# A change to a kernel

A Trainium2 kernel in Tile. Each change is traced through the code before it is run; then its result is given, and at the end why.

## The inputs

From the reference program:

~~~python
D_MODEL = 2048
BATCH = 1
SEQ = 256
DEPTH = 1
CTX_LEN = 256
GRID_W = 64
RW_HEAD = 64
RW_WIDTH = D_MODEL // 2
RW_HEADS = RW_WIDTH // RW_HEAD
DECAY_LORA = 64
AAA_LORA = 64
CONV_W = 3
GN_EPS = 64e-5
MLA_HEADS = 8
QK_NOPE = 128
QK_ROPE = 64
QK_DIM = QK_NOPE + QK_ROPE
V_HEAD = 128
MLA_WIDTH = MLA_HEADS * V_HEAD
Q_LORA = 512
KV_LORA = 256
ROPE_BASE = 10000.0
Q_BLOCK = 128
EPS = 1e-6
IN_WIDTHS = (3 * RW_WIDTH,
             RW_WIDTH,
             2 * DECAY_LORA,
             2 * AAA_LORA,
             Q_LORA,
             KV_LORA,
             QK_ROPE,
             MLA_WIDTH,
             2 * D_MODEL)
IN_WIDTH = sum(IN_WIDTHS)
kernel_name = "hybrid_rwkv7_mla_prefix_dit_block"
f32 = jnp.float32
_drawn_inputs = setup_inputs
def setup_inputs(seed: int = 0) -> dict:
    key = jax.random.key(seed)
    ks = iter(jax.random.split(key, 32))
    nrm = lambda shape, s: jax.random.normal(next(ks), shape, f32) * s
    D = D_MODEL
    conv_centre = jnp.array([0.0, 1.0, 0.0], f32)[None, :, None]
    return {
        "x": nrm((BATCH, SEQ, D), 1.0),
        "c": nrm((BATCH, D), 1.0),
        "ctx": nrm((BATCH, CTX_LEN, D), 1.0),
        "c_ctx": nrm((D,), 1.0),
        "norm_w": 1.0 + nrm((DEPTH, D), 0.05),
        "w_mod": nrm((DEPTH, D, 3 * D), 0.5 * D ** -0.5),
        "b_mod": nrm((DEPTH, 3 * D), 0.01),
        "w_in": nrm((DEPTH, D, IN_WIDTH), D ** -0.5),
        "conv_rkv": conv_centre + nrm((DEPTH, CONV_W, 3 * RW_WIDTH), 0.2),
        "w0": jax.random.uniform(next(ks), (DEPTH, 2, RW_WIDTH), f32, -4.0, 1.0),
        "w_decay_up": nrm((DEPTH, 2, DECAY_LORA, RW_WIDTH), 0.1 * DECAY_LORA ** -0.5),
        "a0": nrm((DEPTH, 2, RW_WIDTH), 0.5),
        "w_a_up": nrm((DEPTH, 2, AAA_LORA, RW_WIDTH), 0.5 * AAA_LORA ** -0.5),
        "k_k": 0.85 + nrm((DEPTH, RW_WIDTH), 0.05),
        "k_a": 1.0 + nrm((DEPTH, RW_WIDTH), 0.05),
        "r_k": nrm((DEPTH, RW_HEADS, RW_HEAD), 0.1),
        "ln_x_w": 1.0 + nrm((DEPTH, RW_WIDTH), 0.05),
        "ln_x_b": nrm((DEPTH, RW_WIDTH), 0.01),
        "q_norm_w": 1.0 + nrm((DEPTH, Q_LORA), 0.05),
        "w_uq": nrm((DEPTH, Q_LORA, MLA_HEADS * QK_DIM), Q_LORA ** -0.5),
        "kv_norm_w": 1.0 + nrm((DEPTH, KV_LORA), 0.05),
        "w_ukv": nrm((DEPTH, KV_LORA, MLA_HEADS * (QK_NOPE + V_HEAD)), KV_LORA ** -0.5),
        "q_gain": 1.0 + nrm((DEPTH, QK_DIM), 0.05),
        "k_gain": 1.0 + nrm((DEPTH, QK_DIM), 0.05),
        "w_branch_rwkv": nrm((DEPTH, RW_WIDTH, D), RW_WIDTH ** -0.5),
        "w_branch_mla": nrm((DEPTH, MLA_WIDTH, D), MLA_WIDTH ** -0.5),
        "w_out": nrm((DEPTH, D, D), D ** -0.5),
    }
def setup_inputs(seed=0):
    import zlib
    import numpy as np
    out = dict(_drawn_inputs(seed))
    spreads = {}
    factors = {'c_ctx': 2.721,
     'norm_w': 3.056,
     'b_mod': 6.903,
     'w_decay_up': 64.0,
     'k_k': 200.0,
     'k_a': 5.99,
     'ln_x_w': 189.801,
     'ln_x_b': 200.0,
     'q_norm_w': 33.243,
     'w_uq': 6.361,
     'kv_norm_w': 34.882,
     'q_gain': 34.015,
     'k_gain': 34.458}
    for name, (base, spread) in spreads.items():
        noise = np.random.default_rng([zlib.crc32(name.encode()), seed]).standard_normal(out[name].shape)
        drawn = base * np.exp(spread * noise) if base else spread * noise
        out[name] = __import__('jax').numpy.asarray(drawn.astype(out[name].dtype))
    for name, factor in factors.items():
        out[name] = (out[name] * factor).astype(out[name].dtype)
    return out
~~~

## The kernel

This version passes the check below. Parts that the changes do not touch are left out, as marked.

~~~python
import math
from contextlib import ExitStack
import concourse.bass as bass
import concourse.tile as tile
from concourse import mybir
from concourse._compat import with_exitstack
F32 = mybir.dt.float32
F32R = mybir.dt.float32r
I32 = mybir.dt.int32
AF = mybir.ActivationFunctionType
ALU = mybir.AluOpType
AX = mybir.AxisListType
P = 128
D = 2048
KT = D // P
T = 256
TT = 2 * T
NPAIR = 8
CH = 64
NCK = TT // CH
NU = NCK
C0 = math.exp(-0.5)
MAGIC = float(0x5F3759DF)
QK_SCALE = 192.0 ** -0.5
_CW = [("ident", 128), ("ones", 128), ("tri", 130), ("mq", 128), ("mr", 128),
# ... lines 26 to 33 left out
_VW = [("norm", 16), ("bsh", 16), ("bsc", 16), ("bg", 16), ("cr", 24), ("ck", 24), ("cv", 24),
       ("a0", 16), ("kk", 8), ("ka", 8), ("rk", 8), ("lnw", 8), ("lnb", 8),
       ("qn", 4), ("kvn", 2), ("qg", 1), ("kg", 1), ("c", 32)]
VO = {}
_o = 0
for _n, _w in _VW:
    VO[_n] = (_o, _w)
    _o += _w
NVEC = _o
# ... lines 43 to 52 stand in the diff
    tc: tile.TileContext,
    xcT: bass.AP,
    xn: bass.AP,
    consts: bass.AP,
    vecs: bass.AP,
    gains: bass.AP,
    w_mod_ss: bass.AP,
# ... lines 60 to 67 stand in the diff
    w_ukv: bass.AP,
    w_br: bass.AP,
    w_out: bass.AP,
    out: bass.AP,
):
    nc = tc.nc
    V, S, E = nc.vector, nc.scalar, nc.tensor
    PSUM = bass.MemoryType.PSUM
    cst = ctx.enter_context(tc.tile_pool(name="cst", bufs=1))
    wp = ctx.enter_context(tc.tile_pool(name="wp", bufs=2))
    dram = ctx.enter_context(tc.tile_pool(name="dram", bufs=2, space=bass.MemoryType.DRAM))
    def dump(name, ap):
        if name in DBG:
            nc.sync.dma_start(DBG[name], ap)
# ... lines 82 to 85 left out
    def con(name):
        o, w = CO[name]
        return cc[:, o:o + w]
    def vec(name, i, n=1):
        o, w = VO[name]
        return vv[:, o + i:o + i + n]
    ident = con("ident")
    dv = cst.tile([P, 48], F32, name="dv")
    ha0, hka, oka = dv[:, 0:16], dv[:, 16:24], dv[:, 24:32]
    V.tensor_scalar(ha0, vec("a0", 0, 16), 0.5, None, ALU.mult)
    V.tensor_scalar(hka, vec("ka", 0, 8), 0.5, None, ALU.mult)
    V.tensor_scalar(oka, vec("ka", 0, 8), -0.5, 1.0, ALU.mult, ALU.add)
    hmh = cst.tile([P, KT, TT], F32R, name="hmh")
    hml = cst.tile([P, KT, TT], F32R, name="hml")
# ... lines 100 to 103 left out
    def rsqrt(pool, out_ap, x, n, tag="rs"):
        y = pool.tile([P, n], F32, name="rs_y", tag=tag + "_y")
        z = pool.tile([P, n], F32, name="rs_z", tag=tag + "_z")
        V.tensor_scalar(z.bitcast(I32), x.bitcast(I32), 1, None, ALU.arith_shift_right)
        V.tensor_scalar(y.bitcast(I32), z.bitcast(I32), -1.0, MAGIC, ALU.mult, ALU.add)
        for i in range(3):
            V.scalar_tensor_tensor(z, y, -0.5, y, ALU.mult, ALU.mult)
            V.tensor_tensor(z, z, x, ALU.mult)
            V.scalar_tensor_tensor(out_ap if i == 2 else y, z, 1.5, y, ALU.add, ALU.mult)
    def split(src, n, hi, lo):
        S.copy(hi, src)
        V.tensor_tensor(lo, src, hi.bitcast(F32), ALU.subtract)
    def weights(src, n):
        w = wp.tile([P, n], F32, name="w", tag="w", bufs=NW)
        nc.sync.dma_start(w, src)
        for i in range(2):
            h = wp.tile([P, n // 2], F32R, name="wh", tag="wh", bufs=NSP)
            l = wp.tile([P, n // 2], F32R, name="wl", tag="wl", bufs=NSP)
            with tc.high_priority(HP):
                split(w[:, n // 2 * i:n // 2 * i + n // 2], n // 2, h, l)
            yield h, l
    def mm3(ps, ah, al, bh, bl, start, stop):
        E.matmul(ps, lhsT=ah, rhs=bh, start=start, stop=False)
        E.matmul(ps, lhsT=ah, rhs=bl, start=False, stop=False)
        E.matmul(ps, lhsT=al, rhs=bh, start=False, stop=stop)
    def conv(dst, ps, taps, j, n):
        S.activation(dst, ps, AF.Copy, scale=vec(taps, 8 + j))
# ... lines 131 to 137 left out
    with tc.tile_pool(name="p1", bufs=2) as p1, tc.tile_pool(name="pp1", bufs=1, space=PSUM) as pp1:
# ... lines 139 to 142 left out
        st = p1.tile([P, 32], F32, name="st", bufs=1)
        S.activation(st, cv2, AF.Tanh, scale=0.5)
# ... lines 145 to 148 left out
        for k in range(KT):
            sq = p1.tile([P, TT], F32, name="sq", tag="sq")
# ... lines 151 to 173 left out
        acc = [pp1.tile([P, TT], F32, name=f"a{i}") for i in range(6)]
        for k in range(KT):
# ... lines 176 to 199 left out
            for i in range(6):
                cs = slice(128 * (i % 3), 128 * (i % 3) + 128)
                wh, wl = wk_[i // 3]
# ... lines 203 to 217 left out
    pp = ctx.enter_context(tc.tile_pool(name="pp", bufs=2, space=PSUM))
    def proj_g(tile_i, n):
        ps = pp.tile([P, 512], F32, name="acc", tag="acc", bufs=2)
        for q in range(2):
            for i, (wh, wl) in enumerate(weights(w_proj[tile_i, q], 1024)):
                for k in range(4):
                    cs = slice(128 * k, 128 * k + 128)
                    kk = 8 * q + 4 * i + k
                    mm3(ps[:, 0:n], wh[:, cs], wl[:, cs], hmh[:, kk, 0:n], hml[:, kk, 0:n], kk == 0, kk == KT - 1)
                    if n > T or k % 2:
                        yield
        return ps[:, 0:n]
    def whole(g):
        while True:
            try:
                next(g)
            except StopIteration as e:
                return e.value
    def proj(tile_i, n):
        return whole(proj_g(tile_i, n))
    gT = cst.tile([P, KT], F32, name="gT")
    def gate_g(j):
        pm = pp.tile([P, 512], F32, name="acc", tag="acc", bufs=2)
        for q in range(2):
            wg = wp.tile([P, 8, P], F32, name="w", tag="w", bufs=NW)
# ... lines 243 to 245 left out
                E.matmul(pm[32 * g:32 * g + 32, 0:P], lhsT=ssil[:, 8 * q + k], rhs=wg[:, k],
                         start=q == 0 and k < 4, stop=q == 1 and k >= 4, tile_position=(0, 32 * g))
            yield
        part = wp.tile([P, P], F32, name="gpart", bufs=1)
        S.copy(part, pm[:, 0:P])
        E.matmul(pm[:, 256:258], lhsT=part, rhs=con("sel2"), start=True, stop=True)
        V.tensor_scalar(gT[:, j:j + 1], pm[:, 256:257], vec("bg", j), None, ALU.add)
# ... lines 253 to 261 stand in the diff
    orwd = dr1.tile([P, 8, T], F32, name="orwd")
    with tc.tile_pool(name="rw", bufs=1) as rw:
        WTs = []
        for i in range(2):
            WTs.append(rw.tile([P, 2, NU, CH], F32, name=f"WT{i}"))
            V.memset(WTs[i], 0.0)
        def mask(n):
            return con(n).rearrange("p (d t) -> p d t", d=2)
        mq, mr, z16, z32 = mask("mq"), mask("mr"), mask("z16"), mask("z32")
        hss = [slice(0, 64), slice(64, 128)]
        def t2(name):
            return rw.tile([P, 512], F32, name=name, tag="t2", bufs=3)
        def t1(name):
            return rw.tile([P, 256], F32, name=name, tag="t1", bufs=1)
        def t3(name):
            return rw.tile([P, 512], F32, name=name, tag="t3", bufs=3)
        def f1(name):
            return rw.tile([P, 256], F32, name=name, tag="f1", bufs=2)
        def wk():
            return pp.tile([P, 512], F32, name="wk", tag="wk", bufs=2)
        def lvp():
            return pp.tile([P, 512], F32, name="lv", tag="lv", bufs=2)
        def chp():
            return pp.tile([P, 512], F32, name="chp", tag="ch", bufs=2)
# ... lines 286 to 289 left out
        ES = 264
        def ecols(t, o0, o1):
            st = ES + o1 - o0
# ... lines 293 to 305 left out
        def bg_z(p):
            gz = rw.tile([P, T], F32, name="gz", bufs=2)
            ps = yield from proj_g(8 + p, T)
            silu_gate(gz, ps, rw.tile([P, T], F32, name="gzt"))
            gzs[p] = gz
        def unit_keys(p):
            ck, cv = ckv[p]
            sq = t2("sq")
# ... lines 314 to 327 left out
            kk = rw.tile([P, TT], F32, name="kk")
            V.scalar_tensor_tensor(kk, ck, vec("kk", p), ps, ALU.mult, ALU.mult)
            kks[p] = kk
        def front(h):
# ... lines 332 to 336 left out
            kk, cr = kks[p], crs.get(p)
            t0 = 0 if lat else T
            WT = WTs[lat]
            ts = slice(t0, t0 + T)
# ... lines 341 to 358 left out
            th, km = t2("th"), t2("km")
# ... lines 360 to 387 left out
            for g in range(2):
                hs = hss[g]
                for d in range(2):
                    V.scalar_tensor_tensor(BK5[hs, d, :, g], v4(th)[hs, d], 0.5, En3[d][hs, :, ex[1 - d]], ALU.mult, ALU.mult)
# ... lines 392 to 394 left out
            AQ = rw.tile([P, 2, 8, CH], F32, name="AQ", bufs=2)
            AQd = AQ.rearrange("p h (d c) t -> p h d c t", d=2)
            AR = rw.tile([P, 2, 2, 4, CH], F32, name="AR") if lat else None
            nb = 4 // na
            for cp in range(na):
                for g in range(2):
                    ps = wk()
                    pv = ps.rearrange("p (d c a t) -> p d c a t", d=2, c=nb, a=na)
                    for d in range(2):
                        for c in range(nb):
                            E.matmul(pv[:, d, c], lhsT=BK[hss[g], 4 * d + nb * cp + c].rearrange("p a t -> p (a t)"),
                                     rhs=Q[hss[g], d, nb * cp + c], start=True, stop=True)
                    cs = slice(nb * cp, nb * cp + nb)
                    V.tensor_tensor(AQd[:, g, :, cs], pv[:, :, :, 0], mq.unsqueeze(2).to_broadcast([P, 2, nb, CH]), ALU.mult)
                    if lat:
                        V.tensor_tensor(AR[:, g, :, cs], pv[:, :, :, 1], mr.unsqueeze(2).to_broadcast([P, 2, nb, CH]), ALU.mult)
                    yield
            dl = dram.tile([8, 8, 16, 16], F32, name="dl", tag="dl")
            for g in range(2):
                for b in range(4):
                    r0 = 64 * g + 16 * b
# ... lines 416 to 437 stand in the diff
            for g in range(2):
                for b in range(4):
                    r0 = 64 * g + 16 * b
                    nc.sync.dma_start(WTu[r0:r0 + 16, :, 16 * b:16 * b + 16],
                                      dw[:, :, 4 * g + b].rearrange("w u r c -> r (w u) c"))
            rho = rw.tile([P, 10], F32, name="rho", bufs=2)
            V.tensor_tensor(rho[:, 0:3], Ep3[0][:, 0:3, 64], En3[0][:, 1:4, 0], ALU.mult)
# ... lines 445 to 451 left out
            if lat:
                kms = t1("kms")
                V.tensor_tensor(kms, km[:, 0:T], km[:, T:TT], ALU.add)
                V.scalar_tensor_tensor(kms, cr, vec("rk", p), kms, ALU.mult, ALU.mult)
                ps = wk()
                E.matmul(ps[:, 0:T], lhsT=con("bones"), rhs=kms, start=True, stop=True)
                bon = rw.tile([P, T], F32, name="bon", bufs=2)
                V.tensor_tensor(bon, cv[:, 0:T], ps[:, 0:T], ALU.mult)
                bons[p] = bon
                yield
            UV = rw.tile([P, 2, 8, CH], F32, name="UV", bufs=2)
            ps = wk()
            for i in range(2):
                E.transpose(ps[:, 128 * i:128 * i + 128], cv[:, t0 + 128 * i:t0 + 128 * i + 128], ident)
            pv = ps[:, 0:T].rearrange("p (c x) -> p c x", x=128)
            UV6 = UV.rearrange("p h (d c two) t -> p h d c two t", d=2, two=2)
            for g in range(2):
                dst = hss[1 - g]
# ... lines 470 to 485 left out
        def back(h):
            p, lat = h // 2, h % 2
            Q, AQ, AR, UV, BKT, rho = halves.pop(h)
            WT = WTs[lat]
# ... lines 490 to 528 left out
            if lat:
                Y = rw.tile([P, 8, CH], F32, name="Y")
                Ml = rw.tile([P, P], F32, name="Mn", tag="Mn", bufs=2)
                for d in range(2):
                    cs = slice(64 * d, 64 * d + 64)
                    V.tensor_scalar(Ml[:, cs], M[:, cs], rho[:, 8 + d:9 + d], None, ALU.mult)
                M = Ml
            for s in range(4):
                us = [s, 7 - s]
# ... lines 538 to 541 left out
                if M is not None and not last:
                    Mr = rw.tile([P, P], F32, name="Mr")
                    for d in range(2):
                        cs = slice(64 * d, 64 * d + 64)
# ... lines 546 to 549 left out
                else:
                    px = chp()
                    for d in range(2):
                        cs = slice(64 * d, 64 * d + 64)
# ... lines 554 to 558 left out
                for d in range(2):
                    cs = slice(64 * d, 64 * d + 64)
# ... lines 561 to 569 left out
                if not last:
                    pm = chp()
                    for d in range(2):
                        cs = slice(64 * d, 64 * d + 64)
# ... lines 574 to 576 left out
                    for d in range(2):
                        cs = slice(64 * d, 64 * d + 64)
# ... lines 579 to 583 left out
                if lat:
                    py = chp()
                    for d in range(2):
                        cs = slice(64 * d, 64 * d + 64)
# ... lines 588 to 599 left out
            V.tensor_tensor(y.rearrange("p (c t) -> p c t", t=CH), Y[:, 0:4], Y[:, 4:8], ALU.add)
            ps = chp()
            E.matmul(ps[:, 0:T], lhsT=con("bones"), rhs=y, start=True, stop=True)
            V.scalar_tensor_tensor(y, ps[:, 0:T], -1.0 / CH, y, ALU.mult, ALU.add)
            ysq = f1("ysq")
            S.activation(ysq, y, AF.Square)
            yield
            ps = chp()
            for i in range(2):
                E.matmul(ps[:, 2 * i:2 * i + 2], lhsT=ysq[:, 128 * i:128 * i + 128], rhs=con("hmean"), start=True, stop=True)
            va = rw.tile([P, 4], F32, name="va")
            V.tensor_scalar(va, ps[:, 0:4], 64e-5, None, ALU.add)
            rv = rw.tile([P, 4], F32, name="rv")
            rsqrt(rw, rv, va, 4, "rf")
            rvb = f1("rvb")
            V.tensor_copy(rvb.rearrange("p (a c) -> p a c", c=CH), rv.unsqueeze(2).to_broadcast([P, 4, CH]))
            yield
            ps = chp()
            for i in range(2):
                E.transpose(ps[:, 128 * i:128 * i + 128], rvb[:, 128 * i:128 * i + 128], ident)
            V.tensor_tensor(y, y, ps[:, 0:T], ALU.mult)
            V.tensor_scalar(y, y, vec("lnw", p), vec("lnb", p), ALU.mult, ALU.add)
            V.tensor_tensor(y, y, bons[p], ALU.add)
            V.scalar_tensor_tensor(y, gzs[p], 0.5, y, ALU.mult, ALU.mult)
            nc.sync.dma_start(orwd[:, p], y)
            yield
# ... lines 626 to 632 stand in the diff
                        yield from bg_k(p + 1)
                    yield from bg_r(p + 1)
# ... lines 635 to 652 stand in the diff
            if h < 2 * NPAIR:
                while p not in ckv or (h % 2 and p not in crs):
                    next(bg)
            f = front(h) if h < 2 * NPAIR else None
            b = back(h - 1) if h else None
            while f is not None or b is not None:
                b = run(b)
                f = run(f, FPB)
                due += BGU
# ... lines 662 to 678 stand in the diff
            return pp.tile([P, 512], F32, name="lv", tag="lv", bufs=2)
        def sco():
            return pp.tile([P, 512], F32, name="chp", tag="ch", bufs=2)
        def rope(dst, src, i, nh):
            s4 = src.rearrange("p n (h a f) -> p n h a f", h=2, a=2)
            d4 = dst.rearrange("p n (h a f) -> p n h a f", h=2, a=2)
            tm = ml.tile([P, 2, 2, 2, 16], F32, name="ropet", tag="ropet")
            c_, s_ = cos3[:, i], sin3[:, i]
            for n in range(nh):
                for a in range(2):
                    V.tensor_tensor(tm[:, n, :, a], s4[:, n, :, 1 - a], s_, ALU.mult)
                    V.tensor_tensor(d4[:, n, :, a], s4[:, n, :, a], c_, ALU.mult)
                V.tensor_tensor(d4[:, n, :, 0], d4[:, n, :, 0], tm[:, n, :, 0], ALU.subtract)
# ... lines 692 to 757 stand in the diff
                for j, (wh, wl) in enumerate(weights(w_uq[hp, q], 768)):
                    k = 2 * q + j
# ... lines 760 to 789 stand in the diff
            qg = ml.tile([P, 2, 2, 64], F32, name="qgt", bufs=1)
            pt = wk()
            for i in range(2):
                for h in range(2):
                    E.transpose(pt[:, 256 * h + 128 * i:256 * h + 128 * i + 128], qf[:, i, h, 0:128], ident)
# ... lines 795 to 826 stand in the diff
                    E.matmul(psc, lhsT=qT[:, h, ts], rhs=kT[:, h], start=True, stop=False)
                    E.matmul(psc, lhsT=qrT[hs, ts], rhs=krT[hs], start=False, stop=True)
                    sc = rq[:, 2 * i + h:2 * i + h + 1]
# ... lines 830 to 866 stand in the diff
        tm = []
        for b in range(2):
            th = mg.tile([P, T], F32, name=f"gth{b}")
            nc.sync.dma_start(th, thd[16 * b + j])
            ps = pp.tile([P, 512], F32, name="chp", tag="ch", bufs=2)
            for i, (wh, wl) in enumerate(weights(w_br[b, j], 1024)):
                for k in range(4):
                    cs = slice(128 * k, 128 * k + 128)
                    mm3(ps[:, 0:T], wh[:, cs], wl[:, cs], obh[b][:, 4 * i + k], obl[b][:, 4 * i + k], i + k == 0, i * 4 + k == 7)
            t = mg.tile([P, T], F32, name=f"gt{b}")
            V.scalar_tensor_tensor(t, th, 1.0, ps[:, 0:T], ALU.add, ALU.mult)
            tm.append(t)
        V.tensor_tensor(tm[0], tm[0], tm[1], ALU.add)
        V.tensor_scalar(tm[0], tm[0], 0.5, None, ALU.mult)
        split(tm[0], T, mh[:, j], ml_[:, j])
    for cb in range(4):
        cs = slice(512 * cb, 512 * cb + 512)
        pg = pp.tile([P, 512], F32, name="wk", tag="wk", bufs=2)
        for j in range(4):
            dg = mg.tile([P, P], F32, name="dg")
            V.tensor_scalar(dg, ident, gT[:, 4 * cb + j:4 * cb + j + 1], None, ALU.mult)
            E.matmul(pg[:, 128 * j:128 * j + 128], lhsT=con("ones"), rhs=dg, start=True, stop=True)
        gx = mg.tile([P, 512], F32, name="gx", bufs=1)
        S.copy(gx, pg)
        tg = ("ch", "lv")[cb % 2]
        po = [pp.tile([P, 512], F32, name=tg, tag=tg, bufs=2) for i in range(2)]
        for q in range(8):
            for jj, (wh, wl) in enumerate(weights(w_out[cb, q], 1024)):
                k = 2 * q + jj
                for i in range(2):
                    ts = slice(128 * i, 128 * i + 128)
# ... lines 898 to 905 left out
def _constants():
# ... lines 907 to 916 left out
    S, Tq = s[:, None], s[None, :]
    two = lambda a, b: np.tile(np.concatenate([a, b], 1).astype(f), (2, 1))
# ... lines 919 to 935 left out
    return np.concatenate([c[n].reshape(P, w) for n, w in _CW], 1)
def _layout(i):
    import numpy as np
    g = {k: np.asarray(v) for k, v in i.items()}
    ca = np.ascontiguousarray
    def ptile(v):
        return v.reshape(-1, P).T
    a = {}
    xc = np.concatenate([g["x"][0], g["ctx"][0]], 0)
    a["xcT"] = ca(xc.T.reshape(KT, P, TT).transpose(1, 0, 2))
    a["xn"] = ca(g["x"][0])
    a["consts"] = _constants()
    bm, cv = g["b_mod"][0], g["conv_rkv"][0]
    v = {
        "norm": ptile(g["norm_w"][0]), "bsh": ptile(bm[:D]), "bsc": ptile(bm[D:2 * D]), "bg": ptile(bm[2 * D:]),
        "cr": np.concatenate([ptile(cv[t, :1024]) for t in range(3)], 1),
        "ck": np.concatenate([ptile(cv[t, 1024:2048]) for t in range(3)], 1),
        "cv": np.concatenate([ptile(cv[t, 2048:]) for t in range(3)], 1),
        "a0": np.concatenate([ptile(g["a0"][0, d]) for d in range(2)], 1),
        "kk": ptile(g["k_k"][0]), "ka": ptile(g["k_a"][0]), "rk": ptile(g["r_k"][0].reshape(-1)),
        "lnw": ptile(g["ln_x_w"][0]), "lnb": ptile(g["ln_x_b"][0]),
        "qn": ptile(g["q_norm_w"][0]), "kvn": ptile(g["kv_norm_w"][0]),
        "qg": ptile(g["q_gain"][0, :P]), "kg": ptile(g["k_gain"][0, :P]),
        "c": np.stack([ptile(g["c"][0]), ptile(g["c_ctx"])], 2).reshape(P, 32),
    }
    a["vecs"] = ca(np.concatenate([v[n].reshape(P, w) for n, w in _VW], 1))
    a["gains"] = ca(np.broadcast_to(np.concatenate([g["q_gain"][0, P:], g["k_gain"][0, P:]])[None], (P, 128)))
    wm = g["w_mod"][0].reshape(KT, P, 3, D)
    ss = wm[:, :, :2].reshape(KT, P, 2, KT, P)
    a["w_mod_ss"] = ca(ss.transpose(3, 1, 0, 2, 4).reshape(KT, P, KT, 256))
    a["w_mod_g"] = ca(wm[:, :, 2].reshape(2, 8, P, KT, P).transpose(3, 0, 2, 1, 4).reshape(KT, 2, P, 1024))
    w = g["w_in"][0]
# ... lines 968 to 981 stand in the diff
    for d in range(2):
        au[d, :, d] = g["w_a_up"][0, d]
    a["aup"] = ca(au.reshape(P, 2, 8, P).transpose(2, 0, 1, 3))
    a["w_uq"] = ca(g["w_uq"][0].reshape(2, 2, P, 4, 384).transpose(3, 0, 2, 1, 4).reshape(4, 2, P, 768))
    a["w_ukv"] = ca(g["w_ukv"][0].reshape(2, P, 4, 512).transpose(2, 1, 0, 3).reshape(4, P, 1024))
    br = np.stack([g["w_branch_rwkv"][0], g["w_branch_mla"][0]])
    a["w_br"] = ca(br.reshape(2, 8, P, KT, P).transpose(0, 3, 2, 1, 4).reshape(2, KT, P, 1024))
# ... lines 989 to 995 stand in the diff
    import concourse.tile as _tile
    from concourse import mybir as _mybir
    from concourse.bass_utils import run_bass_kernel_spmd as _run
    nc = _bacc.Bacc("TRN2", target_bir_lowering=False, num_devices=1)
    laid = _layout(inputs)
    arrays, args = {}, []
    for name in _INS:
        a = laid[name]
        arrays[f"in_{name}"] = a
        args.append(nc.dram_tensor(f"in_{name}", a.shape, _mybir.dt.from_np(a.dtype), kind="ExternalInput").ap())
    args.append(nc.dram_tensor("out_0", (T, D), F32, kind="ExternalOutput").ap())
# ... lines 1007 to 1009 left out
    return _np.asarray(r.results[0]["out_0"]).reshape(1, T, D)
~~~

## The check

Each version is built for the chip and then run in the instruction-level simulator with its race detector on. The run must end, and the outputs must be finite and agree with the reference within bounds. A version can fail by a data race, a semaphore race, a deadlock, NaN or inf, wrong values, a read of memory that it has not written, or a refusal by the build. The simulator fills memory that was never written with NaN and refuses most reads of bytes that still belong to an earlier tile. Tile gives a tile its slot at its first write; tiles of one tag take their slots in the order in which the code first writes them, while other ready work may be reordered; a deadlock over slots is found when the kernel is built. The race detector takes semaphore waits and drains, with what follows from them, as order. Queue order serves between TensorE's matmuls and transposes, except in the row-tile case below; on another engine it does not order a compute instruction's write after an earlier compute instruction's read, whatever the distance. It also counts as data races, when nothing orders them, two engines on one PSUM bank and 32-partition quadrant, reads included; two matmuls from different row tiles of one tiling mode into one bank and quadrant; and two Pool instructions in which different Q7 cores both read or both write the same 16 partitions, the cores being counted from each operand's start partition. A wait on an engine's compute instruction covers its earlier compute instructions. Most reads of SBUF or PSUM bytes last written under another tensor's name are refused, padding included.

## Change 1, to the kernel above

~~~diff
--- before.py
+++ after.py
@@ -43,10 +43,13 @@
 DBG = {}
 NSP = 3
 NW = 3
-MGN = [8, 4, 4, 4, 4, 4, 4, 0]
+MGN = [5, 3, 3, 3, 3, 3, 3, 8]
 BGU = 1.7
+BGM = 0.8
+M1 = 20
 FPB = 1
 HP = 500
+HS = 1
 @with_exitstack
 def hybrid_block(
     ctx: ExitStack,
@@ -60,8 +63,7 @@
     w_mod_g: bass.AP,
     w_first: bass.AP,
     w_proj: bass.AP,
-    w_kvd: bass.AP,
-    w_qd: bass.AP,
+    w_kr: bass.AP,
     wup: bass.AP,
     aup: bass.AP,
     w_uq: bass.AP,
@@ -253,9 +255,49 @@
     dr1 = ctx.enter_context(tc.tile_pool(name="dr1", bufs=1, space=bass.MemoryType.DRAM))
     thd = dr1.tile([2 * KT, P, T], F32, name="thd")
     def merge_gate_g(i):
+        ps = yield from proj_g(40 + i, T)
         th = wp.tile([P, T], F32, name="th", tag="th", bufs=2)
-        S.activation(th, (yield from proj_g(40 + i, T)), AF.Tanh, scale=0.5)
+        S.activation(th, ps, AF.Tanh, scale=0.5)
         nc.sync.dma_start(thd[i], th)
+    zmd = dr1.tile([8, P, T], F32, name="zmd")
+    kvd = dr1.tile([P, 2, TT], F32, name="kvd")
+    qdd = dr1.tile([P, 4, T], F32, name="qdd")
+    krd = dr1.tile([64, TT], F32, name="krd")
+    def zm_g(i):
+        ps = yield from proj_g(16 + i, T)
+        th = wp.tile([P, T], F32, name="th", tag="th", bufs=2)
+        S.activation(th, ps, AF.Tanh, scale=0.5)
+        V.scalar_tensor_tensor(th, th, 1.0, ps, ALU.add, ALU.mult)
+        nc.sync.dma_start(zmd[i], th)
+        done.add(("zm", i))
+    done = set()
+    def spill(dst, ps):
+        th = wp.tile([P, T], F32, name="th", tag="th", bufs=2)
+        t = th[0:dst.shape[0]]
+        S.copy(t, ps)
+        nc.sync.dma_start(dst, t)
+    def kv_g(i):
+        ps = yield from proj_g(76 + i, TT)
+        for j in range(2):
+            spill(kvd[:, i, T * j:T * j + T], ps[:, T * j:T * j + T])
+    def q_g(i):
+        spill(qdd[:, i], (yield from proj_g(72 + i, T)))
+        done.add(("q", i))
+    def kr_g():
+        ps = pp.tile([P, 512], F32, name="acc", tag="acc", bufs=2)
+        for i, (wh, wl) in enumerate(weights(w_kr, 1024)):
+            for k in range(8):
+                cs = slice(64 * k, 64 * k + 64)
+                kk = 8 * i + k
+                mm3(ps[0:64], wh[:, cs], wl[:, cs], hmh[:, kk], hml[:, kk], kk == 0, kk == KT - 1)
+                yield
+        for j in range(2):
+            spill(krd[:, T * j:T * j + T], ps[0:64, T * j:T * j + T])
+    def run(g, n=1):
+        for _ in range(n):
+            if g is not None and next(g, "end") == "end":
+                return None
+        return g
     def silu_gate(dst, ps, tmp):
         S.activation(tmp, ps, AF.Tanh, scale=0.5)
         V.scalar_tensor_tensor(dst, tmp, 1.0, ps, ALU.add, ALU.mult)
@@ -416,22 +458,23 @@
                     nc.sync.dma_start(dl[:, 4 * g + b].rearrange("u r c -> r u c"), AQ[r0:r0 + 16, g, :, 16 * b:16 * b + 16])
             ln = rw.tile([64, 16, 16], F32, name="ln", tag="ln")
             nc.sync.dma_start(ln.rearrange("p r c -> p (r c)"), dl.rearrange("u h r c -> (u h) (r c)"))
-            X = rw.tile([64, 16, 16], F32, name="X")
-            V.tensor_copy(X[0:32], ln[0:32])
-            V.tensor_copy(X[32:64], ln[32:64].rearrange("p r c -> p c r"))
-            pr = rw.tile([64, 16, 16], F32, name="pr", tag="ln")
-            for k in range(14, 0, -1):
-                m = 15 - k
-                V.tensor_tensor(pr[:, 0:k, 0:m], X[:, 0:k, k:k + 1].to_broadcast([64, k, m]),
-                                X[:, k, k + 1:16].unsqueeze(1).to_broadcast([64, k, m]), ALU.mult)
-                V.tensor_tensor(X[:, 0:k, k + 1:16], X[:, 0:k, k + 1:16], pr[:, 0:k, 0:m], ALU.add)
-            V.memset(X.rearrange("p r c -> p (r c)")[:, 0:256:17], 1.0)
-            wt = rw.tile([64, 2, 16, 16], F32, name="wt")
-            XT = X.rearrange("p r c -> p c r")
-            S.copy(wt[0:32, 0], X[0:32])
-            S.copy(wt[0:32, 1], XT[0:32])
-            S.copy(wt[32:64, 1], X[32:64])
-            S.copy(wt[32:64, 0], XT[32:64])
+            with tc.high_priority(HS):
+                X = rw.tile([64, 16, 16], F32, name="X")
+                V.tensor_copy(X[0:32], ln[0:32])
+                V.tensor_copy(X[32:64], ln[32:64].rearrange("p r c -> p c r"))
+                pr = rw.tile([64, 16, 16], F32, name="pr", tag="ln")
+                for k in range(14, 0, -1):
+                    m = 15 - k
+                    V.tensor_tensor(pr[:, 0:k, 0:m], X[:, 0:k, k:k + 1].to_broadcast([64, k, m]),
+                                    X[:, k, k + 1:16].unsqueeze(1).to_broadcast([64, k, m]), ALU.mult)
+                    V.tensor_tensor(X[:, 0:k, k + 1:16], X[:, 0:k, k + 1:16], pr[:, 0:k, 0:m], ALU.add)
+                V.memset(X.rearrange("p r c -> p (r c)")[:, 0:256:17], 1.0)
+                wt = rw.tile([64, 2, 16, 16], F32, name="wt")
+                XT = X.rearrange("p r c -> p c r")
+                S.copy(wt[0:32, 0], X[0:32])
+                S.copy(wt[0:32, 1], XT[0:32])
+                S.copy(wt[32:64, 1], X[32:64])
+                S.copy(wt[32:64, 0], XT[32:64])
             dw = dram.tile([2, 8, 8, 16, 16], F32, name="dw", tag="dw")
             nc.sync.dma_start(dw.rearrange("w u h r c -> (u h) w (r c)"), wt.rearrange("p w r c -> p w (r c)"))
             WTu = WT.rearrange("p w u t -> p (w u) t")
@@ -626,7 +669,6 @@
         def background():
             yield from bg_r(0)
             yield from bg_z(0)
-            m = 0
             for p in range(NPAIR):
                 if p + 1 < NPAIR:
                     if p + 1 not in ckv:
@@ -635,18 +677,14 @@
                     yield from bg_z(p + 1)
                 yield from gate_g(2 * p)
                 yield from gate_g(2 * p + 1)
-                for i in range(MGN[p]):
-                    yield from merge_gate_g(m)
-                    m += 1
-            while m < 2 * KT:
-                yield from merge_gate_g(m)
-                m += 1
+                for _ in range(MGN[p]):
+                    if extra:
+                        yield from extra.pop(0)
+            while extra:
+                yield from extra.pop(0)
+        extra = [merge_gate_g(i) for i in range(M1)] + [kv_g(i) for i in range(2)] + [kr_g()] + \
+            [q_g(i) for i in range(4)] + [zm_g(i) for i in range(8)] + [merge_gate_g(i) for i in range(M1, 2 * KT)]
         bg = background()
-        def run(g, n=1):
-            for _ in range(n):
-                if g is not None and next(g, "end") == "end":
-                    return None
-            return g
         due = 0.0
         for h in range(2 * NPAIR + 1):
             p = h // 2
@@ -662,17 +700,19 @@
                 while due >= 1:
                     due -= 1
                     next(bg, None)
-        for _ in bg:
-            pass
+        while ("q", 3) not in done:
+            next(bg)
     cvs.close()
     late = ctx.enter_context(tc.tile_pool(name="late", bufs=1))
-    oml = late.tile([P, 8, T], F32, name="oml")
+    obh = {1: late.tile([P, 8, T], F32R, name="obh1")}
+    obl = {1: late.tile([P, 8, T], F32R, name="obl1")}
     with tc.tile_pool(name="ml", bufs=2) as ml:
         gb = ml.tile([P, 128], F32, name="gb", bufs=1)
         nc.sync.dma_start(gb, gains)
         qgr, kgr = gb[:, 0:64], gb[:, 64:128]
         cos3 = con("cos").rearrange("p (i h f) -> p i h f", i=2, h=2)
         sin3 = con("sin").rearrange("p (i h f) -> p i h f", i=2, h=2)
+        ones = con("ones")
         def wk():
             return pp.tile([P, 512], F32, name="wk", tag="wk", bufs=2)
         def big():
@@ -692,66 +732,68 @@
                 V.tensor_tensor(d4[:, n, :, 1], d4[:, n, :, 1], tm[:, n, :, 1], ALU.add)
         ss = ml.tile([P, 16], F32, name="ss", bufs=1)
         rs = ml.tile([P, 8], F32, name="rs", bufs=1)
-        junk = ml.tile([P, 512], F32, name="junk", bufs=1)
-        kvd = ml.tile([P, 4, 320], F32, name="kvd", tag="dn", bufs=1)
-        pk = [big(), big(), pp.tile([P, 512], F32, name="acc", tag="acc", bufs=2),
-              pp.tile([P, 512], F32, name="acc", tag="acc", bufs=2)]
-        for q in range(8):
-            for j, (wh, wl) in enumerate(weights(w_kvd[q], 640)):
-                k = 2 * q + j
-                for i in range(4):
-                    ts = slice(128 * i, 128 * i + 128)
-                    mm3(pk[i][:, 0:320], hmh[:, k, ts], hml[:, k, ts], wh, wl, k == 0, k == KT - 1)
-        for i in range(4):
-            S.copy(kvd[:, i], pk[i][:, 0:320])
-        for i in range(4):
-            S.activation(junk[:, 0:256], kvd[:, i, 0:256], AF.Square, accum_out=ss[:, i:i + 1])
-            S.activation(junk[:, 0:64], kvd[:, i, 256:320], AF.Square, accum_out=ss[:, 8 + i:9 + i])
-        V.tensor_scalar(ss[:, 0:4], ss[:, 0:4], 1.0 / 256, 1e-6, ALU.mult, ALU.add)
-        rsqrt(ml, rs[:, 0:4], ss[:, 0:4], 4)
+        rs2 = ml.tile([P, 8], F32, name="rs2", bufs=1)
+        junk = ml.tile([P, 192], F32, name="junk", bufs=1)
         kr = ml.tile([P, 4, 64], F32, name="kr", bufs=1)
         krr = ml.tile([P, 2, 64], F32, name="krr", bufs=1)
-        for i in range(4):
-            V.tensor_tensor(kr[:, i], kvd[:, i, 256:320], kgr, ALU.mult)
-        for i in range(2):
-            rope(krr[:, i:i + 1], kr[:, i:i + 1], i, 1)
-        kvn = ml.tile([P, 2, TT], F32, name="kvn", tag="nn", bufs=1)
-        pk = [wk(), wk()]
-        for i in range(4):
-            V.tensor_scalar(kvd[:, i, 0:256], kvd[:, i, 0:256], rs[:, i:i + 1], None, ALU.mult)
-            for k in range(2):
-                E.transpose(pk[k][:, 128 * i:128 * i + 128], kvd[:, i, 128 * k:128 * k + 128], ident)
-        for k in range(2):
-            V.tensor_scalar(kvn[:, k], pk[k], vec("kvn", k), None, ALU.mult)
         kvh = ml.tile([P, 2, TT], F32R, name="kvh", bufs=1)
         kvl = ml.tile([P, 2, TT], F32R, name="kvl", bufs=1)
-        split(kvn, 1024, kvh, kvl)
-        pk = [big(), big()]
-        for q in range(8):
-            for j, (wh, wl) in enumerate(weights(w_qd[q], 1024)):
-                k = 2 * q + j
-                for i in range(2):
-                    ts = slice(128 * i, 128 * i + 128)
-                    mm3(pk[i], hmh[:, k, ts], hml[:, k, ts], wh, wl, k == 0, k == KT - 1)
-        qd = ml.tile([P, 2, 512], F32, name="qd", tag="dn", bufs=1)
-        for i in range(2):
-            S.copy(qd[:, i], pk[i])
-        for i in range(2):
-            S.activation(junk, qd[:, i], AF.Square, accum_out=ss[:, 4 + i:5 + i])
-        V.tensor_scalar(ss[:, 4:6], ss[:, 4:6], 1.0 / 512, 1e-6, ALU.mult, ALU.add)
-        rsqrt(ml, rs[:, 4:6], ss[:, 4:6], 2)
-        qn = ml.tile([P, 4, T], F32, name="qn", tag="nn", bufs=1)
-        pk = [wk(), wk()]
-        for i in range(2):
-            V.tensor_scalar(qd[:, i], qd[:, i], rs[:, 4 + i:5 + i], None, ALU.mult)
-            for k in range(4):
-                o = 256 * (k % 2) + 128 * i
-                E.transpose(pk[k // 2][:, o:o + 128], qd[:, i, 128 * k:128 * k + 128], ident)
-        for k in range(4):
-            V.tensor_scalar(qn[:, k], pk[k // 2][:, 256 * (k % 2):256 * (k % 2) + 256], vec("qn", k), None, ALU.mult)
         qnh = ml.tile([P, 4, T], F32R, name="qnh", bufs=1)
         qnl = ml.tile([P, 4, T], F32R, name="qnl", bufs=1)
-        split(qn, 1024, qnh, qnl)
+        def down():
+            kvr = ml.tile([P, 2, TT], F32, name="kvr", tag="raw")
+            nc.sync.dma_start(kvr, kvd)
+            krw = ml.tile([64, TT], F32, name="krw", bufs=1)
+            nc.sync.dma_start(krw, krd)
+            qdr = ml.tile([P, 4, T], F32, name="qdr", tag="raw")
+            nc.sync.dma_start(qdr, qdd)
+            pss = wk()
+            for k in range(2):
+                sq = ml.tile([P, TT], F32, name="sq", tag="Pm")
+                S.activation(sq, kvr[:, k], AF.Square)
+                for i in range(4):
+                    E.matmul(pss[:, 8 * k + 2 * i:8 * k + 2 * i + 2], lhsT=sq[:, 128 * i:128 * i + 128], rhs=ones[:, 0:2],
+                             start=True, stop=True)
+            sq = ml.tile([P, TT], F32, name="sq", tag="Pm")
+            S.activation(sq[0:64], krw, AF.Square)
+            for i in range(4):
+                E.matmul(pss[:, 16 + 2 * i:18 + 2 * i], lhsT=sq[0:64, 128 * i:128 * i + 128], rhs=ones[0:64, 0:2],
+                         start=True, stop=True)
+            for j in range(2):
+                sq = ml.tile([P, 2, T], F32, name="sq", tag="Pm")
+                S.activation(sq, qdr[:, 2 * j:2 * j + 2], AF.Square)
+                for k in range(2):
+                    for i in range(2):
+                        o = 24 + 4 * (2 * j + k) + 2 * i
+                        E.matmul(pss[:, o:o + 2], lhsT=sq[:, k, 128 * i:128 * i + 128], rhs=ones[:, 0:2], start=True, stop=True)
+            yield
+            st = ml.tile([P, 40], F32, name="st", bufs=1)
+            V.tensor_copy(st, pss[:, 0:40])
+            s2 = st.rearrange("p (n two) -> p n two", two=2)[:, :, 0]
+            V.tensor_tensor(ss[:, 0:4], s2[:, 0:4], s2[:, 4:8], ALU.add)
+            V.tensor_copy(ss[:, 8:12], s2[:, 8:12])
+            V.tensor_tensor(ss[:, 4:6], s2[:, 12:14], s2[:, 14:16], ALU.add)
+            V.tensor_tensor(ss[:, 6:8], s2[:, 16:18], s2[:, 18:20], ALU.add)
+            V.tensor_tensor(ss[:, 4:6], ss[:, 4:6], ss[:, 6:8], ALU.add)
+            V.tensor_scalar(ss[:, 0:4], ss[:, 0:4], 1.0 / 256, 1e-6, ALU.mult, ALU.add)
+            V.tensor_scalar(ss[:, 4:6], ss[:, 4:6], 1.0 / 512, 1e-6, ALU.mult, ALU.add)
+            rsqrt(ml, rs[:, 0:6], ss[:, 0:6], 6)
+            V.tensor_tensor(rs2[:, 0:6], rs[:, 0:6], rs[:, 0:6], ALU.mult)
+            for k in range(2):
+                V.tensor_scalar(kvr[:, k], kvr[:, k], vec("kvn", k), None, ALU.mult)
+            split(kvr, 1024, kvh, kvl)
+            for k in range(4):
+                V.tensor_scalar(qdr[:, k], qdr[:, k], vec("qn", k), None, ALU.mult)
+            split(qdr, 1024, qnh, qnl)
+            pt = wk()
+            for i in range(4):
+                E.transpose(pt[:, 64 * i:64 * i + 64], krw[:, 128 * i:128 * i + 128], ident[0:64, 0:64])
+            for i in range(4):
+                V.tensor_tensor(kr[:, i], pt[:, 64 * i:64 * i + 64], kgr, ALU.mult)
+            for i in range(2):
+                rope(krr[:, i:i + 1], kr[:, i:i + 1], i, 1)
+            yield
+        ups = {}
         def up(hp):
             pq = [big(), big()]
             for q in range(2):
@@ -760,30 +802,38 @@
                     for i in range(2):
                         ts = slice(128 * i, 128 * i + 128)
                         mm3(pq[i][:, 0:384], qnh[:, k, ts], qnl[:, k, ts], wh, wl, k == 0, k == 3)
+                    yield
             qf = ml.tile([P, 2, 2, 192], F32, name="qf", bufs=1)
             sq = ml.tile([P, 16], F32, name="sqs")
             for i in range(2):
                 V.tensor_copy(qf[:, i].rearrange("p h c -> p (h c)"), pq[i][:, 0:384])
                 for h in range(2):
                     S.activation(junk[:, 0:192], qf[:, i, h], AF.Square, accum_out=sq[:, 2 * i + h:2 * i + h + 1])
+                V.tensor_scalar(sq[:, 2 * i:2 * i + 2], sq[:, 2 * i:2 * i + 2], rs2[:, 4 + i:5 + i], None, ALU.mult)
             vf = ml.tile([P, 4, 2, 128], F32, name="vf")
             kf = ml.tile([P, 4, 2, 128], F32, name="kf", bufs=1)
             wkv = list(weights(w_ukv[hp], 1024))
             for i in range(4):
                 ts = slice(128 * i, 128 * i + 128)
-                pk = pp.tile([P, 512], F32, name="acc", tag="acc", bufs=2)
+                pk = big()
                 for k in range(2):
                     mm3(pk, kvh[:, k, ts], kvl[:, k, ts], *wkv[k], k == 0, k == 1)
                 pv = pk.rearrange("p (h c) -> p h c", h=2)
-                S.copy(vf[:, i], pv[:, :, 128:256])
+                S.activation(vf[:, i], pv[:, :, 128:256], AF.Copy, scale=rs[:, i:i + 1])
                 V.tensor_copy(kf[:, i], pv[:, :, 0:128])
                 for h in range(2):
                     S.activation(junk[:, 0:128], kf[:, i, h], AF.Square, accum_out=sq[:, 4 + 2 * i + h:5 + 2 * i + h])
-                V.tensor_scalar(sq[:, 4 + 2 * i:6 + 2 * i], sq[:, 4 + 2 * i:6 + 2 * i], ss[:, 8 + i:9 + i], None, ALU.add)
+                V.tensor_scalar(sq[:, 4 + 2 * i:6 + 2 * i], sq[:, 4 + 2 * i:6 + 2 * i], rs2[:, i:i + 1], ss[:, 8 + i:9 + i],
+                                ALU.mult, ALU.add)
+                yield
             V.tensor_scalar(sq[:, 0:12], sq[:, 0:12], 1.0 / 192, 1e-6, ALU.mult, ALU.add)
             rq = ml.tile([P, 12], F32, name="rq")
             rsqrt(ml, rq, sq[:, 0:12], 12)
-            V.tensor_scalar(rq[:, 0:4], rq[:, 0:4], QK_SCALE, None, ALU.mult)
+            rk = ml.tile([P, 8], F32, name="rk")
+            for i in range(2):
+                V.tensor_scalar(rq[:, 2 * i:2 * i + 2], rq[:, 2 * i:2 * i + 2], rs[:, 4 + i:5 + i], QK_SCALE, ALU.mult, ALU.mult)
+            for i in range(4):
+                V.tensor_scalar(rk[:, 2 * i:2 * i + 2], rq[:, 4 + 2 * i:6 + 2 * i], rs[:, i:i + 1], None, ALU.mult)
             qT = ml.tile([P, 2, T], F32, name="qT")
             qrT = ml.tile([P, T], F32, name="qrT")
             qr = ml.tile([P, 2, 2, 64], F32, name="qr")
@@ -795,32 +845,42 @@
                 V.tensor_tensor(qg[:, i], qf[:, i, :, 128:192], qgr.unsqueeze(1).to_broadcast([P, 2, 64]), ALU.mult)
                 rope(qr[:, i], qg[:, i], i, 2)
             S.activation(qT.rearrange("p h t -> p (h t)"), pt, AF.Copy, scale=vec("qg", 0))
+            yield
             pt = wk()
             for i in range(2):
                 E.transpose(pt[:, 128 * i:128 * i + 128], qr[:, i].rearrange("p h c -> p (h c)"), ident)
             S.copy(qrT, pt[:, 0:T])
+            yield
             kT = ml.tile([P, 2, TT], F32, name="kT")
             krT = ml.tile([P, TT], F32, name="krT")
             krh = ml.tile([P, 4, 2, 64], F32, name="krh", bufs=1)
             for i in range(4):
                 for h in range(2):
-                    r_ = rq[:, 4 + 2 * i + h:5 + 2 * i + h]
-                    V.tensor_scalar(kf[:, i, h], kf[:, i, h], r_, None, ALU.mult)
-                    V.tensor_scalar(krh[:, i, h], krr[:, i] if i < 2 else kr[:, i], r_, None, ALU.mult)
+                    V.tensor_scalar(kf[:, i, h], kf[:, i, h], rk[:, 2 * i + h:2 * i + h + 1], None, ALU.mult)
+                    V.tensor_scalar(krh[:, i, h], krr[:, i] if i < 2 else kr[:, i], rq[:, 4 + 2 * i + h:5 + 2 * i + h], None, ALU.mult)
             for h in range(2):
                 pt = wk()
                 for i in range(4):
                     E.transpose(pt[:, 128 * i:128 * i + 128], kf[:, i, h], ident)
                 S.activation(kT[:, h], pt, AF.Copy, scale=vec("kg", 0))
+                yield
             pt = wk()
             for i in range(4):
                 E.transpose(pt[:, 128 * i:128 * i + 128], krh[:, i].rearrange("p h c -> p (h c)"), ident)
             V.tensor_copy(krT, pt)
-            return qT, qrT, kT, krT, vf, rq
-        def attend(hp, qT, qrT, kT, krT, vf, rq):
+            yield
+            ups[hp] = (qT, qrT, kT, krT, vf, rq)
+        def attend(hp):
+            qT, qrT, kT, krT, vf, rq = ups.pop(hp)
             for h in range(2):
+                hh = 2 * hp + h
+                gm = ml.tile([P, T], F32, name="gm")
+                while ("zm", hh) not in done:
+                    next(bg)
+                nc.sync.dma_start(gm, zmd[hh])
                 hs = slice(64 * h, 64 * h + 64)
                 PT = ml.tile([P, 4, T], F32, name="PT")
+                pend = []
                 for i in range(2):
                     ts = slice(128 * i, 128 * i + 128)
                     psc = sco()
@@ -830,37 +890,47 @@
                     st = ml.tile([P, 4], F32, name="sm")
                     V.tensor_reduce(st[:, 0:1], psc, AX.X, ALU.max)
                     V.scalar_tensor_tensor(st[:, 1:2], st[:, 0:1], -1.0, sc, ALU.mult, ALU.mult)
-                    Pm = ml.tile([P, TT], F32, name="Pm")
+                    Pm = ml.tile([P, TT], F32, name="Pm", tag="Pm")
                     S.activation(Pm, psc, AF.Exp, scale=sc, bias=st[:, 1:2], accum_out=st[:, 2:3])
                     V.reciprocal(st[:, 3:4], st[:, 2:3])
                     V.tensor_scalar(Pm, Pm, st[:, 3:4], None, ALU.mult)
+                    pend.append(Pm)
+                    yield
+                for i in range(2):
+                    ts = slice(128 * i, 128 * i + 128)
                     pt = wk()
                     for k in range(4):
-                        E.transpose(pt[:, 128 * k:128 * k + 128], Pm[:, 128 * k:128 * k + 128], ident)
+                        E.transpose(pt[:, 128 * k:128 * k + 128], pend[i][:, 128 * k:128 * k + 128], ident)
                     S.copy(PT[:, :, ts], pt.rearrange("p (k t) -> p k t", k=4))
+                    yield
                 po = sco()
                 for k in range(4):
                     E.matmul(po[:, 0:T], lhsT=vf[:, k, h], rhs=PT[:, k], start=k == 0, stop=k == 3)
-                hh = 2 * hp + h
                 og = ml.tile([P, T], F32, name="og")
-                S.copy(og, po[:, 0:T])
-                gm = ml.tile([P, T], F32, name="gm")
-                tg = ml.tile([P, T], F32, name="tg")
-                silu_gate(gm, proj(16 + hh, T), tg)
-                V.scalar_tensor_tensor(oml[:, hh], gm, 0.5, og, ALU.mult, ALU.mult)
-        nxt = up(0)
-        for hp in range(4):
-            cur, nxt = nxt, up(hp + 1) if hp < 3 else None
-            attend(hp, *cur)
-    dump("oml", oml)
+                V.scalar_tensor_tensor(og, gm, 0.5, po[:, 0:T], ALU.mult, ALU.mult)
+                split(og, T, obh[1][:, hh], obl[1][:, hh])
+                yield
+        due = 0.0
+        for stage in range(6):
+            us = [down()] if stage == 0 else [up(stage - 1)] if stage < 5 else []
+            at = [attend(stage - 2)] if stage > 1 else []
+            gs = us + at
+            while gs:
+                gs = [g for g in gs if run(g) is not None]
+                due += BGM
+                while due >= 1:
+                    due -= 1
+                    next(bg, None)
     mg = ctx.enter_context(tc.tile_pool(name="mg", bufs=2))
-    obh = [mg.tile([P, 8, T], F32R, name=f"obh{b}", bufs=1) for b in range(2)]
-    obl = [mg.tile([P, 8, T], F32R, name=f"obl{b}", bufs=1) for b in range(2)]
-    for p in range(NPAIR):
-        orw = mg.tile([P, T], F32, name="orw")
-        nc.sync.dma_start(orw, orwd[:, p])
-        split(orw, T, obh[0][:, p], obl[0][:, p])
-    split(oml, 8 * T, obh[1], obl[1])
+    obh[0] = mg.tile([P, 8, T], F32R, name="obh0", bufs=1)
+    obl[0] = mg.tile([P, 8, T], F32R, name="obl0", bufs=1)
+    orw = mg.tile([P, 8, T], F32, name="orw", bufs=1)
+    for q in range(2):
+        qs = slice(4 * q, 4 * q + 4)
+        nc.sync.dma_start(orw[:, qs], orwd[:, qs])
+        split(orw[:, qs], 4 * T, obh[0][:, qs], obl[0][:, qs])
+    for _ in bg:
+        pass
     mh = mg.tile([P, KT, T], F32R, name="mh", bufs=1)
     ml_ = mg.tile([P, KT, T], F32R, name="mlo", bufs=1)
     for j in range(KT):
@@ -968,14 +1038,13 @@
     o = np.cumsum([0, 3072, 1024, 128, 128, 512, 256, 64, 1024, 4096])
     wr, wk, wv = w[:, :1024], w[:, 1024:2048], w[:, 2048:3072]
     wzr, wwd, wad, wqd = w[:, o[1]:o[2]], w[:, o[2]:o[3]], w[:, o[3]:o[4]], w[:, o[4]:o[5]]
-    wkv, wzm, wmg = w[:, o[5]:o[7]], w[:, o[7]:o[8]], w[:, o[8]:o[9]]
+    wkv, wkr, wzm, wmg = w[:, o[5]:o[6]], w[:, o[6]:o[7]], w[:, o[7]:o[8]], w[:, o[8]:o[9]]
     first = np.concatenate([wwd, wad, wk[:, :128], wv[:, :128], wk[:, 128:256], wv[:, 128:256]], 1)
     a["w_first"] = ca(first.reshape(KT, P, 768))
-    allp = np.concatenate([wr, wzr, wzm, wk, wv, wmg], 1)
+    allp = np.concatenate([wr, wzr, wzm, wk, wv, wmg, wqd, wkv], 1)
     nt = allp.shape[1] // P
     a["w_proj"] = ca(allp.reshape(2, 8, P, nt, P).transpose(3, 0, 2, 1, 4).reshape(nt, 2, P, 1024))
-    a["w_kvd"] = ca(wkv.reshape(8, 2, P, 320).transpose(0, 2, 1, 3).reshape(8, P, 640))
-    a["w_qd"] = ca(wqd.reshape(8, 2, P, 512).transpose(0, 2, 1, 3).reshape(8, P, 1024))
+    a["w_kr"] = ca(wkr.reshape(KT, P, 64).transpose(1, 0, 2).reshape(P, 1024))
     up = np.concatenate([g["w_decay_up"][0], g["w0"][0][:, None]], 1)
     a["wup"] = ca(up.reshape(2, 65, 8, P).transpose(2, 1, 0, 3))
     au = np.zeros((2, 64, 2, 1024), np.float32)
@@ -989,7 +1058,7 @@
     a["w_out"] = ca(g["w_out"][0].reshape(8, 2, P, 4, 512).transpose(3, 0, 2, 1, 4).reshape(4, 8, P, 1024))
     return a
 _INS = ["xcT", "xn", "consts", "vecs", "gains", "w_mod_ss", "w_mod_g", "w_first", "w_proj",
-        "w_kvd", "w_qd", "wup", "aup", "w_uq", "w_ukv", "w_br", "w_out"]
+        "w_kr", "wup", "aup", "w_uq", "w_ukv", "w_br", "w_out"]
 def kernel(**inputs):
     import numpy as _np
     import concourse.bacc as _bacc
~~~

### Trace

1. Hunks in order.
- Constants: `MGN` new, `BGM`, `M1`, `HS` added.
- Arguments: `w_kr` replaces `w_kvd` and `w_qd`.
- `merge_gate_g` takes `th` after its projection. New DRAM tiles `zmd`, `kvd`, `qdd`, `krd`; new generators `zm_g`, `kv_g`, `q_g`, `kr_g` (wp tags `w`, `wh`, `wl`, `th`; PSUM tag `acc`). `run` moves up.
- Front solve: wrapped in `tc.high_priority(HS)`.
- `background`: pops from `extra`; the rw block ends once `("q", 3)` is done.
- `late`: `obh1`/`obl1` replace `oml`.
- `down`: new, tags `raw`, `Pm`, `wk`. `up` and `attend` become generators; `pk` moves from `acc` to `lv`.
- Merge phase: `obh`/`obl` become dicts, `orw` is one tile, `bg` is drained.
- `_layout` and `_INS`: follow the new inputs.

2. Priority block. Does it span a yield or reorder the shared `ln` slot? No yield lies inside it. `pr` shares tag `ln` with `ln`, and both `V.tensor_copy` reads of `ln` come before the first write of `pr`. Tag order is code order, so priority cannot put `pr` first.

3. Projection indices. `allp` holds wr 0-7, wzr 8-15, wzm 16-23, wk 24-31, wv 32-39, wmg 40-71, wqd 72-75, wkv 76-77. The calls use 16+i, 40+i, 72+i and 76+i, all matching. `wkv` is now `o[5]:o[6]`, 256 columns, so nt = 78. `w_kr` puts input tile kk at columns 64·kk; each half of 512 columns gives 8 slices with kk = 8i+k. Output `ps[0:64]` spans 512 fp32, one bank. `start` falls on kk 0 and `stop` on 15.

4. Spills. `t = th[0:dst.shape[0]]` is 128 rows for kv and q, and 64 for kr. DRAM reads: `kvd` is written at i=0,1 and j=0,1, all of it; `qdd` at i=0..3; `krd` in both halves. `down` is traced after `while ("q", 3) not in done`, and kv, kr and q precede zm in `extra`, so every byte has a writer earlier in the trace and the Tile dependency carries the DMA wait.

5. Can `bg` still need the rw pool after it closes? Extras consumed: 5 by p=0, then 8, 11, 14, 17, 20, 23, and up to 31 in p=7. `q_g(3)` is number 27 (20+2+1+4), so it runs in p=7, after every `bg_k`, `bg_r`, `bg_z` and after `gate_g(14)`, `gate_g(15)`. What remains uses wp, pp, dr1 and cst only. `gT` is complete.

6. Slots for interleaved weights. Question: can up and bg hold more than three of `wh`/`wl`? In the `w_uq` loop `up` yields after using a half, so it holds none of `wh` and one `w` awaiting its second half. `list(weights(w_ukv[hp], 1024))` keeps two `wh` and two `wl` across three yields. A T-wide `proj_g` yields at k=1 and k=3 and is live on at most one half. Peak is 2+1 = 3 = `NSP`. For `w`: one pinned by up, one by bg, one new, or 3 = `NW`.

7. The forced loop `while ("zm", hh) not in done: next(bg)`. A stage with `up` takes about 14 rounds, 11 bg steps, against 16 for two zm projections, so bg may run many steps while `up` sits in the ukv loop. Then two `wh` stay pinned and bg rotates in the third: each half's matmuls precede, in the trace, the next half's first write. No tile waits on an instruction later in the trace, given allocation from the free slots; the loop closes without a cycle. `next(bg)` cannot exhaust, since zm 0-7 are in `extra`.

8. PSUM tags. `acc` is now bg's alone in this phase. `up` holds both `lv` banks in `pq`, reads them into `qf`, then takes `pk = big()` one at a time. `wk` and `ch` tiles are each filled and read before a yield, except `pss`, live over one yield in `down`, where nothing else runs but bg. No tag exceeds two.

9. ml tags. `Pm`, two slots: `pend` holds both until the second loop transposes them; h=1 follows. `qT`, `qrT`, `kT`, `krT`, `vf`, `rq` have two slots: `up(s-1)` fills one while `attend(s-2)` reads the other. `ups[hp]` is set a stage before `ups.pop(hp)`. `down`'s five `sq` tiles are used one after another, and `sq[0:64]` is read only on rows 0-63.

10. Statistics. `pss` columns: kv 0-15, kr 16-23, q from 24+4m+2i up to 39, so the copy of 0:40 reads nothing unwritten. Each is one start/stop matmul; clearing bits leaves finished data, as the Trainium skill's PSUM page states. `s2` indices: kv [0:4]+[4:8], kr [8:12], q 12-13, 14-15, 16-17, 18-19. The five adds match. The K=64 matmuls all start at row 0, so no second row tile meets in that bank.

11. Algebra. kv and q enter unnormalised. Key square sums become `rs2`·sum + kr sum; k gets `rk = rq*rs`, v gets `rs` on copy, the rope part only `rq`, as before. Query: `rs2` inside its norm, then `rs`·QK_SCALE in `rq[:, 0:4]`, used as `sc`. `zmd` stores (tanh+1)·ps, twice silu; `V.scalar_tensor_tensor(og, gm, 0.5, po...)` restores it, with a single PSUM input. All agree.

12. Shapes. `krw` [64,128] transposed against `ident[0:64, 0:64]` gives [128,64]; `kr` gets the same values as before. Copy with a pointer scale already occurs in `conv`.

13. Space, ml phase per partition. ml: kvh/kvl/qnh/qnl 16384, raw 8192, vf, kT and PT 8192 each, qT, krT, Pm and kf 4096 each, the rest about 21100: about 86560 bytes. late 16384. wp: w 12288, wh and wl 12288, th 2048, gpart 512, total 27136. cst: hmh/hml 65536 plus constants. Some constant widths are left out; around 14 KiB is plausible. The sum is near 205 KiB against about 208 usable, a gap of about 3 KiB but not exact. In the merge phase, late+obh0+obl0+orw is 40 KiB against 42 before.

14. Merge phase. All `thd` rows are written before `for j in range(KT)` because `for _ in bg` drains first. `obh[1]` is filled for hh 0-7 by `split(og, ...)`, and `obh[0]` in two halves of four. The removed final split of `oml` leaves no reader behind.

15. Weighing. No printed line yields a fault. The riskiest new access is the bg weight halves while `wkv` is pinned; three slots just suffice, closed by `proj_g` finishing each half before the next. Remaining doubt lies in that slot fit and the partly hidden SBUF total. The forecast is that it passes.

Verdict before the run: it passes the check (chance of passing: 83 in 100).

### Result

The version passed the check.

## Why change 1 passed

A near version produced NaN or inf:

~~~text
NonfiniteError: zmd_1289 has 32768 nan elements, 100%
~~~

From that version to this one:

~~~diff
--- before.py
+++ after.py
@@ -270,4 +270,6 @@
         V.scalar_tensor_tensor(th, th, 1.0, ps, ALU.add, ALU.mult)
         nc.sync.dma_start(zmd[i], th)
+        done.add(("zm", i))
+    done = set()
     def spill(dst, ps):
         th = wp.tile([P, T], F32, name="th", tag="th", bufs=2)
@@ -281,4 +283,5 @@
     def q_g(i):
         spill(qdd[:, i], (yield from proj_g(72 + i, T)))
+        done.add(("q", i))
     def kr_g():
         ps = pp.tile([P, 512], F32, name="acc", tag="acc", bufs=2)
@@ -698,5 +701,5 @@
                     due -= 1
                     next(bg, None)
-        while len(extra) > 2 * KT - M1 + 8:
+        while ("q", 3) not in done:
             next(bg)
     cvs.close()
@@ -873,4 +876,6 @@
                 hh = 2 * hp + h
                 gm = ml.tile([P, T], F32, name="gm")
+                while ("zm", hh) not in done:
+                    next(bg)
                 nc.sync.dma_start(gm, zmd[hh])
                 hs = slice(64 * h, 64 * h + 64)
~~~

The easiest place to break is `nc.sync.dma_start(gm, zmd[hh])` in `attend`. The writer is `zm_g`, advanced by the paced `bg` generator. The code's rule is that a generator's DMA exists only once the generator has been run past it; Tile can order a read only behind writes already traced.

Pacing does not guarantee that. An `up` takes 14 rounds, so `BGM = 0.8` gives about 11 steps, while two T-wide projections need 16. The line that keeps it right is `while ("zm", hh) not in done: next(bg)`, with `done.add(("zm", i))` placed after `nc.sync.dma_start(zmd[i], th)`.

The near version lacked both lines. Its message, 32768 NaN elements in `zmd`, equals 128 × 256, one slice of the eight: a read traced before its writer. The message does not say which slice.

The old test `len(extra) > 2 * KT - M1 + 8` counted pops: 47 − 27 = 20, so it could stop with `q_g(3)` popped but unfinished. `("q", 3)` waits for the traced spill. The message names no `qdd` fault; likely the main loop had already carried `bg` past `q_g(3)` there (not run).

On a chip. No chip run of this version is shown, and a pass in the simulator leaves that open.

The trace in hindsight. No step decided it fully. Step 7 met the deciding loop but tested only slots and exhaustion; it never said that the loop puts the `zmd` write before the `gm` read. Its own count, 11 steps against 16, shows the need. Step 4 did this correctly for `qdd`, `kvd` and `krd`, and step 14 for `thd`.

Step 10 is false in "The five adds match": the merges are four `V.tensor_tensor` adds, with one `V.tensor_copy` for `ss[:, 8:12]`.

Step 15 named the weight halves as the riskiest access, whereas the near run points to `zmd`.

The pass settles the slot fit, which step 7 rested on "given allocation from the free slots", and the SBUF total, which step 13 estimated over left-out constant widths.

To carry over. When a paced background generator writes a DRAM tile for a later phase, check that each reader comes only after that generator has been forced past its store, by a mark set after the store is issued or by draining the generator. Counting generators popped from a list does not show that they have finished.
